# A change to a kernel

A Trainium2 kernel in Tile. Each change is traced through the code before it is run; then its result is given, and at the end why.

## The inputs

From the reference program:

~~~python
D_MODEL = 1024
BATCH = 1
SEQ = 1024
DEPTH = 1
N_MEM = 256
A_HEADS = 4
A_HEAD_DIM = 64
A_V_DIM = 2 * A_HEAD_DIM
B_GROUPS = ((128, 1), (512, 4), (2048, 16))
B_HEADS_PER_GROUP = 4
B_HEAD_DIM = 128
C_HEADS = 4
C_HEAD_DIM = 128
N_BRANCHES = 3
BRANCH_WIDTH = 512
D_FF = -(-8 * D_MODEL // (3 * 256)) * 256
Q_BLOCK = 128
EPS = 1e-6
ALIBI_MAX_BIAS = 8.0
A_QK_COLS = A_HEADS * 2 * A_HEAD_DIM
A_V_COLS = A_HEADS * A_V_DIM
B_COLS = len(B_GROUPS) * B_HEADS_PER_GROUP * B_HEAD_DIM
C_Q_COLS = C_HEADS * C_HEAD_DIM
IN_SIZES = (A_QK_COLS, A_QK_COLS, A_V_COLS, B_COLS, B_COLS, B_COLS, C_Q_COLS)
D_IN = sum(IN_SIZES)
DEPTH_2 = 2
MEM_LEN = 256
HEAD_DIM = 64
N_MIX_HEADS = D_MODEL // HEAD_DIM
N_MEM_HEADS = 4
N_TOK_HEADS = N_MIX_HEADS - N_MEM_HEADS
TOK_WIDTH = N_TOK_HEADS * HEAD_DIM
MEM_WIDTH = N_MEM_HEADS * HEAD_DIM
MIX_WIDTH = TOK_WIDTH + MEM_WIDTH
Q_LORA = 384
KV_LORA = 256
QK_NOPE = 64
QK_ROPE = 32
V_DIM = HEAD_DIM
QK_DIM = QK_NOPE + QK_ROPE
CONV_W = 4
def setup_inputs(seed=0):
    out = dict(first_inputs(seed))
    for name, value in second_inputs(seed + 1).items():
        if name != "x":
            out[name + "_2"] = value
    return out
def setup_inputs(seed=0):
    import zlib
    import numpy as np
    out = dict(_drawn_inputs(seed))
    spreads = {}
    factors = {'norm_mix': 3.367,
     'b_gate': 8.0,
     'a_q_norm': 5.952,
     'a_k_norm': 6.366,
     'a_lambda_k1': 8.0,
     'a_lambda_q2': 8.0,
     'a_subln': 6.578,
     'b_q_norm': 8.0,
     'b_k_norm': 8.0,
     'mem_norm': 8.0,
     'c_q_norm': 8.0,
     'c_k_norm': 8.0,
     'norm_ffn': 3.95,
     'mem_2': 3.108,
     'mla_q_norm_2': 8.0,
     'mla_w_uq_2': 2.713,
     'mla_kv_norm_2': 8.0,
     'lru_conv_b_2': 6.271,
     'lru_b_rgate_2': 64.0,
     'lru_b_igate_2': 64.0,
     'w_mem_kv_2': 2.995,
     'ln_g_2': 3.972,
     'ln_b_2': 3.506}
    for name, (base, spread) in spreads.items():
        noise = np.random.default_rng([zlib.crc32(name.encode()), seed]).standard_normal(out[name].shape)
        drawn = base * np.exp(spread * noise) if base else spread * noise
        out[name] = __import__('jax').numpy.asarray(drawn.astype(out[name].dtype))
    for name, factor in factors.items():
        out[name] = (out[name] * factor).astype(out[name].dtype)
    return out
~~~

## The kernel

This version passes the check below. Parts that the changes do not touch are left out, as marked.

~~~python
import math
from contextlib import contextmanager
from itertools import chain, islice
import concourse.bass as bass
import concourse.tile as tile
from concourse import mybir
from concourse.masks import make_identity
F32 = mybir.dt.float32
F32R = mybir.dt.float32r
F16 = mybir.dt.float16
I32 = mybir.dt.int32
AF = mybir.ActivationFunctionType
ALU = mybir.AluOpType
AX = mybir.AxisListType
PSUM = bass.MemoryType.PSUM
DRAM = bass.MemoryType.DRAM
P = 128
T = 1024
D = 1024
NTB = T // P
DFF = 2816
EPS = 1e-6
ALPHA = 4.0 ** 0.25
LAMBDA_INIT = 0.8 - 0.6 * math.exp(-0.3 * 0)
SLOPES_A = [2.0 ** (-8.0 * i / 4) for i in range(1, 5)]
SLOPES_B = [2.0 ** (-8.0 * i / 12) for i in range(1, 13)]
DILATION = [1, 4, 16]
MASKED = -(2.0 ** 100)
INV_FREQ = [
    float.fromhex(s)
    for s in (
        "0x1.0000000000000p+0", "0x1.1feb340000000p-1", "0x1.43d1360000000p-2", "0x1.6c310e0000000p-3",
        "0x1.99999a0000000p-4", "0x1.ccab860000000p-5", "0x1.030dc40000000p-5", "0x1.235a720000000p-6",
        "0x1.47ae140000000p-7", "0x1.7089380000000p-8", "0x1.9e7c6e0000000p-9", "0x1.d22a500000000p-10",
        "0x1.0624de0000000p-10", "0x1.26d42c0000000p-11", "0x1.4b96be0000000p-12", "0x1.74eea60000000p-13",
    )
]
def two_pi_parts(n, bits):
    from fractions import Fraction
    two_pi = Fraction(6283185307179586476925286766559005768394, 10 ** 39)
    parts = []
    for i in range(n):
        e = math.floor(math.log2(float(two_pi)))
        q = Fraction(2) ** (e - bits + 1)
        v = (two_pi // q) * q if i < n - 1 else Fraction(float(two_pi))
        parts.append(float(v))
        two_pi -= v
    return parts
class Kernel:
    def __init__(self, tc, ins, out):
        self.tc, self.nc, self.I, self.out = tc, tc.nc, ins, out
        self.n = 0
    BASE = {"wr": 2, "wh": 4, "wl": 4, "st1": 10, "st2": 8, "st4": 8, "st8": 4, "st8i": 1, "st12": 2, "lw": 1}
    PHASES = [
        {"pa": 9, "pe": 6, "px": 2, "hl": 2, "nm": 2, "sq": 2, "oa": 1, "bb": 1, "bst": 3, "bcs": 2, "gt": 2, "ev": 3},
        {"pa": 9, "pe": 8, "px": 4, "nm": 2, "sq": 1, "ev": 4},
        {"ct": 10, "u": 4, "hl": 8, "nm": 2, "ev": 2, "rp": 1, "kr": 2},
        {"pb": 8, "e": 2, "u": 4, "hl": 3, "nm": 2, "ev": 2, "av": 1},
        {"pb": 7, "u": 8, "gb": 2, "hl": 2, "nm": 4, "ev": 3, "bns": 2, "av": 1},
    ]
    BANKS = [
        {"mm": 3, "sc": 2, "tr": 2, "pv": 1},
        {"mm": 6, "tr": 2},
        {"mm": 5, "tr": 2, "pv": 1},
        {"mm": 1, "sc": 2, "tr": 2, "pv": 1},
        {"mm": 3, "sc": 1, "tr": 2, "pv": 1},
    ]
    @contextmanager
    def phase(self, i):
        with self.tc.tile_pool(name=f"p{i}", bufs=1) as self.work, self.tc.tile_pool(
            name=f"ps{i}", bufs=1, space=PSUM
        ) as self.psp:
            self.bufs, self.banks = self.PHASES[i], self.BANKS[i]
            yield
    def name(self, s):
        self.n += 1
        return f"{s}{self.n}"
    def sb(self, tag, shape, dtype=F32):
        pool, bufs = (self.base, self.BASE) if tag in self.BASE else (self.work, self.bufs)
        return pool.tile(list(shape), dtype, name=self.name(tag), tag=tag, bufs=bufs[tag])
    def pa(self, shape=(P, 1024), dtype=F32):
        return self.sb("pa", shape, dtype)
    def pb(self, shape=(P, 1024), dtype=F32):
        return self.sb("pb", shape, dtype)
    def pe(self, shape=(P, 1024), dtype=F32):
        return self.sb("pe", shape, dtype)
    def px(self, shape=(P, 1024), dtype=F32):
        return self.sb("px", shape, dtype)
    def hl(self):
        t = self.sb("hl", (P, 2, 512), F32R)
        return t, t[:, 0, :], t[:, 1, :]
    def ev(self, shape=(P, 512), dtype=F32):
        return self.sb("ev", shape, dtype)
    def t2(self, name):
        return self.tp.tile([P, 4, 512], F32R, name=self.name(name), tag="t2", bufs=8)
    def st(self, n):
        return self.sb(f"st{n}", (P, n))
    def ps(self, tag):
        return self.psp.tile([P, 512], F32, name=self.name(tag), tag=tag, bufs=self.banks[tag])
    def ps2(self, tag):
        return self.psp.tile([P, 1024], F32, name=self.name(tag), tag=tag, bufs=self.banks[tag])
    def scratch(self, shape, s="scr"):
        nm = self.name(s)
        return self.dram.tile(list(shape), F32, name=nm, tag=nm)
    def dma(self, out, in_):
        self.nc.sync.dma_start(out=out, in_=in_)
    def split(self, h, l, src, scale=None):
        nc = self.nc
        if scale is None:
            nc.scalar.copy(h, src)
            nc.vector.tensor_sub(l, src, h.bitcast(F32))
        else:
            nc.scalar.activation(out=h, in_=src, func=AF.Copy, scale=scale)
            nc.vector.scalar_tensor_tensor(
                out=l, in0=src, scalar=scale, in1=h.bitcast(F32), op0=ALU.mult, op1=ALU.subtract
            )
    def weights(self, parts, a, b):
        n = a * b
        ts = [self.sb(tag, (P, 1024), dt) for tag, dt in (("wr", F32), ("wh", F32R), ("wl", F32R))]
        raw, hi, lo = [t[:, :n].rearrange("p (a b) -> p a b", a=a) for t in ts]
        for dst, src in parts:
            self.dma(dst(raw), src)
        self.nc.scalar.copy(ts[1][:, :n], ts[0][:, :n])
        self.weight_lo.tensor_tensor(
            out=ts[2][:, :n], in0=ts[0][:, :n], in1=ts[1][:, :n].bitcast(F32), op=ALU.subtract
        )
        return hi, lo
    def slab(self, w, c0, n=128):
        k = w.shape[0] // P
        h, l = self.weights([(lambda t: t, w.rearrange("(k p) m -> p k m", p=P)[:, :, c0:c0 + n])], k, n)
        return [(h[:, i, :], l[:, i, :]) for i in range(k)]
    def pieces(self, w, c0, n):
        k = w.shape[0] // P
        out = []
        for i in range(0, k, 2):
            m = min(2, k - i)
            src = w[i * P:(i + m) * P, c0:c0 + n].rearrange("(k p) m -> p k m", p=P)
            h, l = self.weights([(lambda t: t, src)], m, n)
            out += [(h[:, j, :], l[:, j, :]) for j in range(m)]
        return out
    def mm3(self, out, pairs):
        terms = [t for (ah, al), (bh, bl) in pairs for t in ((ah, bh), (ah, bl), (al, bh))]
        self.mmf(out, terms)
    def mmw(self, out, pairs, side, first):
        if not first:
            return self.mm3(out, pairs)
        head, tail = [], []
        for (ah, al), (bh, bl) in pairs:
            head += [(ah, bh), (al, bh) if side else (ah, bl)]
            tail.append((ah, bl) if side else (al, bh))
        self.mmf(out, head + tail)
    def mmf(self, out, pairs, stop=True):
        n = len(pairs)
        for i, (a, b) in enumerate(pairs):
            self.nc.tensor.matmul(out, lhsT=a, rhs=b, start=(i == 0), stop=(stop and i == n - 1))
    def rstd(self, ss, n, d):
        nc = self.nc
        r = self.st(n)
        nc.gpsimd.tensor_scalar(r, ss, 1.0 / d, EPS, op0=ALU.mult, op1=ALU.add)
        nc.gpsimd.tensor_tensor(out=r, in0=r, in1=self.neghalf.to_broadcast([P, n]), op=ALU.pow)
        return r
    def row_rstd(self, x, d):
        ss = self.st(2)
        for i in range(2):
            junk = self.sb("sq", (P, 512))
            self.nc.scalar.activation(
                out=junk[:, :d // 2], in_=x[:, i * d // 2:(i + 1) * d // 2], func=AF.Square, accum_out=ss[:, i:i + 1]
            )
        s1 = self.st(1)
        self.nc.gpsimd.tensor_tensor(out=s1, in0=ss[:, 0:1], in1=ss[:, 1:2], op=ALU.add)
        return self.rstd(s1, 1, d)
    def transpose4(self, srcs, rows=P):
        ps = self.ps("tr")
        for j, s in enumerate(srcs):
            self.nc.tensor.transpose(ps[:rows, j * P:(j + 1) * P], s, self.ident)
        return ps
    def to_fm(self, src, dst, tb):
        for half in range(2):
            ps = self.transpose4([src[:, (half * 4 + j) * P:(half * 4 + j + 1) * P] for j in range(4)])
            v = ps.rearrange("p (c t) -> p c t", c=4)
            h, l = dst(half, tb)
            self.split(h, l, v)
    def constants(self):
        nc, c, I = self.nc, self.cst, self.I
        self.ident = c.tile([P, P], F32, name="ident")
        make_identity(nc, self.ident)
        self.neghalf = c.tile([P, 1], F32, name="neghalf")
        nc.gpsimd.memset(self.neghalf, -0.5)
        self.base_e = c.tile([P, 1], F32, name="base_e")
        nc.gpsimd.memset(self.base_e, math.e)
        self.ident_r = c.tile([P, P], F32R, name="ident_r")
        nc.vector.tensor_copy(self.ident_r, self.ident)
        m = self.ev((P, P))
        nc.gpsimd.memset(m, 0.0)
        nc.gpsimd.affine_select(
            out=m, in_=m, pattern=[[-1, P]], compare_op=ALU.is_ge, fill=MASKED, base=0, channel_multiplier=1
        )
        self.mask_r = c.tile([P, P], F32R, name="mask_r")
        nc.vector.tensor_copy(self.mask_r, m)
    def small_constants(self):
        nc, c, I = self.nc, self.cst, self.I
        lv = self.ev((P, 4, 64))
        for i, k in enumerate(("a_lambda_q1", "a_lambda_k1", "a_lambda_q2", "a_lambda_k2")):
            self.dma(lv[:, i, :], I[k][0:1, :].to_broadcast([P, 64]))
        prod = self.ev((P, 2, 64))
        for i in range(2):
            nc.vector.tensor_tensor(out=prod[:, i], in0=lv[:, 2 * i], in1=lv[:, 2 * i + 1], op=ALU.mult)
# ... lines 208 to 211 left out
        self.neglam = c.tile([P, 1], F32, name="neglam")
        nc.vector.tensor_sub(self.neglam, ex[:, 1:2], ex[:, 0:1])
        nc.vector.tensor_scalar(self.neglam, self.neglam, LAMBDA_INIT, None, op0=ALU.subtract)
        g = c.tile([P, 6], F32, name="gains")
# ... lines 216 to 220 left out
        self.gk = c.tile([P, 3], F32, name="gk")
# ... lines 222 to 226 left out
        self.g_sub = c.tile([P, 1], F32, name="g_sub")
        self.dma(self.g_sub, I["a_subln"].rearrange("o d -> d o"))
        nc.vector.tensor_scalar(self.g_sub, self.g_sub, 1.0 - LAMBDA_INIT, None, op0=ALU.mult)
        self.hb_gate = c.tile([P, 24], F32, name="hb_gate")
        self.dma(self.hb_gate, I["b_gate"].rearrange("o (c p) -> p (o c)", p=P))
        nc.vector.tensor_scalar(self.hb_gate, self.hb_gate, 0.5, None, op0=ALU.mult)
        self.gains_mla = c.tile([P, 5], F32, name="gains_mla")
        self.dma(self.gains_mla[:, 0:3], I["mla_q_norm_2"].rearrange("o (c p) -> p (o c)", p=P))
        self.dma(self.gains_mla[:, 3:5], I["mla_kv_norm_2"].rearrange("o (c p) -> p (o c)", p=P))
    def rope_tables(self):
        nc, c = self.nc, self.cst
        self.cos = c.tile([P, NTB, 16], F32, name="cos")
        self.sin2 = c.tile([P, NTB, 2, 16], F32, name="sin2")
        pi_ = self.sb("st8i", (P, NTB), I32)
        self.dma(pi_, self.I["positions_2"].rearrange("o (b p) -> p (o b)", p=P))
        pf = self.st(8)
        nc.vector.tensor_copy(pf, pi_)
        ang = self.ev((P, NTB, 16))
        for j in range(16):
            nc.vector.tensor_scalar(ang[:, :, j], pf, INV_FREQ[j], None, op0=ALU.mult)
        k = self.ev((P, NTB, 16))
        magic = 1.5 * 2.0 ** 23
        nc.vector.tensor_scalar(k, ang, 1.0 / (2.0 * math.pi), magic, op0=ALU.mult, op1=ALU.add)
# ... lines 250 to 259 left out
    def head_norm(self, ps, nh, hd):
        nc = self.nc
        sq = self.sb("sq", (P, 512))
        nc.scalar.activation(out=sq, in_=ps, func=AF.Square)
        ss = self.st(nh)
        nc.vector.tensor_reduce(out=ss, in_=sq.rearrange("p (h d) -> p h d", h=nh), axis=AX.X, op=ALU.add)
        r = self.rstd(ss, nh, hd)
        out = self.sb("nm", (P, 512))
        nc.vector.tensor_tensor(
            out=out.rearrange("p (h d) -> p h d", h=nh), in0=ps.rearrange("p (h d) -> p h d", h=nh),
            in1=r.unsqueeze(2).to_broadcast([P, nh, hd]), op=ALU.mult,
        )
        return out
    def mem_operand(self, src, gain):
        nc = self.nc
        ht = [self.pa((P, 4, 256), F32R) for _ in range(4)]
        for mb in range(2):
            m = self.pe()
            self.dma(m, src[mb * P:(mb + 1) * P, :])
            if gain is not None:
                r = self.row_rstd(m, D)
                xs = self.px()
                nc.vector.scalar_tensor_tensor(out=xs, in0=m, scalar=r, in1=gain, op0=ALU.mult, op1=ALU.mult)
                m = xs
            c = slice(mb * P, (mb + 1) * P)
            self.to_fm(m, lambda half, tb: (ht[half][:, :, c], ht[2 + half][:, :, c]), mb)
        return lambda k, c: (ht[k // 4][:, k % 4, c], ht[2 + k // 4][:, k % 4, c])
    def mem_kv(self):
        nc, I = self.nc, self.I
        gain = self.pa()
        self.dma(gain, I["mem_norm"][0:1, :].to_broadcast([P, D]))
        op = self.mem_operand(I["mem"][0], gain)
        self.ckT = self.scratch([P, 2, 4, 256], "ckT")
        self.cv = self.scratch([256, 2, 512], "cv")
        for part in range(2):
            w = self.pieces(I["w_mem_kv"][0], part * 512, 512)
            for mb in range(2):
                ps = self.ps("mm")
                c = slice(mb * P, (mb + 1) * P)
                self.mmw(ps, [(op(k, c), w[k]) for k in range(8)], 1, mb == 0)
                t, h, l = self.hl()
                if part == 0:
                    kn = self.head_norm(ps, 4, 128)
# ... lines 303 to 309 left out
    def mem_kv_2(self):
        I = self.I
# ... lines 312 to 314 left out
        full = slice(0, 256)
        for layer in range(2):
            w = I["w_mem_kv_2"][layer]
            for c in range(2):
                s = self.slab(w, c * P)
                ps = self.ps("mm")
                self.mm3(ps[:, :256], [(s[k], op(k, full)) for k in range(8)])
                t, h, l = self.hl()
                self.split(h[:, :256], l[:, :256], ps[:, :256])
                self.dma(
                    self.mk[layer][:, c * P:(c + 1) * P, :].rearrange("i p t -> p i t"), t[:, :, :256].bitcast(F32)
                )
            s = self.pieces(w, 256, 256)
            for mb in range(2):
                c = slice(mb * P, (mb + 1) * P)
                ps = self.ps("mm")
                self.mmw(ps[:, :256], [(op(k, c), s[k]) for k in range(8)], 1, mb == 0)
                t, h, l = self.hl()
                self.split(h[:, :256], l[:, :256], ps[:, :256])
                for i in range(2):
                    self.dma(self.mv[layer][c, :, i, :], t[:, i, :256].bitcast(F32).rearrange("p (h e) -> p h e", h=4))
    def make_hT(self):
        nc, I = self.nc, self.I
        self.hT = [self.tp.tile([P, 4, T], F32R, name=self.name("hT"), tag="t4", bufs=4) for _ in range(4)]
        gain = self.pa()
        for tb in range(NTB):
            c = slice(tb * P, (tb + 1) * P)
            x = self.pe()
            self.dma(x, I["x"][0, c, :])
            if tb == 0:
                self.dma(gain, I["norm_mix"][0:1, :].to_broadcast([P, D]))
            r = self.row_rstd(x, D)
            xs = self.px()
            nc.vector.scalar_tensor_tensor(out=xs, in0=x, scalar=r, in1=gain, op0=ALU.mult, op1=ALU.mult)
            self.to_fm(xs, lambda half, tb: (self.hT[half][:, :, c], self.hT[2 + half][:, :, c]), tb)
            if tb == 0:
                w = self.pieces(I["w_in"][0], 0, 512)
        return w
    def hT_lhs(self, k, tb, g):
        out = []
        for t in (self.hT[k // 4], self.hT[2 + k // 4]):
            t = t[:, k % 4, :]
            if g == 0:
                out.append(t[:, tb * P:(tb + 1) * P])
            elif g == 1:
                r, j = tb // 2, tb % 2
                out.append(t.rearrange("p (i r) -> p r i", r=4)[:, r, j * P:(j + 1) * P])
            else:
                out.append(t.rearrange("p (i r) -> p r i", r=8)[:, tb, :])
        return tuple(out)
    def hT_rhs(self, k, th):
        return tuple(t[:, k % 4, th * 512:(th + 1) * 512] for t in (self.hT[k // 4], self.hT[2 + k // 4]))
    def in_proj(self, c0, g, evac, w=None):
        w = w or self.pieces(self.I["w_in"][0], c0, 512)
        for tb in range(NTB):
            ps = self.ps("mm")
            self.mmw(ps, [(self.hT_lhs(k, tb, g), w[k]) for k in range(8)], 1, tb == 0)
            evac(tb, ps)
    def gates(self):
        nc, I = self.nc, self.I
        self.gate_s = [[self.scratch([P, 512], "gate") for _ in range(2)] for _ in range(24)]
        for c in range(24):
            w = self.slab(I["w_gate"][0], c * P)
            for th in range(2):
                ps = self.ps("mm")
                self.mmw(ps, [(w[k], self.hT_rhs(k, th)) for k in range(8)], 0, th == 0)
                t = self.sb("gt", (P, 512))
                nc.scalar.activation(out=t, in_=ps, func=AF.Tanh, scale=0.5, bias=self.hb_gate[:, c:c + 1])
                self.dma(self.gate_s[c][th], t)
            yield
    def evac_qk(self, dst, nh, hd, scale):
        def f(tb, ps):
            n = self.head_norm(ps, nh, hd)
            tp = self.transpose4([n[:, j * P:(j + 1) * P] for j in range(4)])
            t, h, l = self.hl()
            self.split(h, l, tp, scale=scale)
            for i in range(2):
                self.dma(
                    dst[:, i, :, tb * P:(tb + 1) * P].rearrange("h p t -> p h t"),
                    t[:, i, :].bitcast(F32).rearrange("p (h t) -> p h t", h=4),
                )
        return f
    def evac_v(self, dst):
        def f(tb, ps):
            t = self.ev()
            self.nc.vector.tensor_copy(t, ps)
            self.dma(dst[tb * P:(tb + 1) * P, :], t)
        return f
    def proj_a(self, w0):
        self.aq = self.scratch([4, 2, P, T], "aq")
        self.ak = self.scratch([4, 2, P, T], "ak")
        self.av = self.scratch([T, 512], "av")
        self.in_proj(0, 0, self.evac_qk(self.aq, 8, 64, None), w0)
        self.in_proj(512, 0, self.evac_qk(self.ak, 8, 64, self.gk[:, 0:1]))
        self.in_proj(1024, 0, self.evac_v(self.av))
    def attn_a(self):
# ... lines 411 to 420 left out
        for hd in range(4):
# ... lines 422 to 439 left out
            for th in range(2):
                o = self.sb("oa", (P, 4, P))
# ... lines 442 to 481 left out
                sq = self.sb("sq", (P, 4, P))
# ... lines 483 to 486 left out
                on = self.sb("nm", (P, 4, P))
# ... lines 488 to 490 left out
                yield
    def store_out(self, branch, chunk, th, src, scale):
        t, h, l = self.hl()
        self.split(h, l, src, scale=scale)
        self.dma(self.outT[branch][th][:, :, chunk, :], t.bitcast(F32))
    def proj_c(self):
        self.cq = self.scratch([4, 2, P, T], "cq")
        self.in_proj(6144, 0, self.evac_qk(self.cq, 4, 128, None))
    def softmax_rows(self, tiles, e, scale):
        nc = self.nc
        nm, l, r = self.st(4), self.st(4), self.st(4)
# ... lines 502 to 551 left out
            def f(tb, ps):
                n = self.head_norm(ps, 4, 128)
                tp = self.transpose4([n[:, j * P:(j + 1) * P] for j in range(4)])
                t = self.ev()
                if scale is None:
                    self.nc.scalar.copy(t, tp)
                else:
                    self.nc.scalar.activation(out=t, in_=tp, func=AF.Copy, scale=scale)
                self.dma(
                    dst[:, :, tb * P:(tb + 1) * P].rearrange("h p t -> p h t"), t.rearrange("p (h t) -> p h t", h=4)
                )
# ... lines 563 to 574 left out
        pattern, base = [([[0, 1], [1, 256]], -64), ([[-128, 2], [1, 256]], 0), ([[0, 1], [1, 128]], 0)][g]
# ... lines 576 to 588 left out
    def token_rows(self, ap, g, th):
        if g == 0:
            return ap[th * 512:(th + 1) * 512, :].rearrange("(t p) c -> p t c", p=P)
        if g == 1:
            return ap.rearrange("(j p r) c -> p r j c", p=P, r=4)[:, 2 * th:2 * th + 2]
        return ap.rearrange("(p r) c -> p r c", r=8)[:, 4 * th:4 * th + 4]
    def attn_b(self, g):
# ... lines 596 to 601 left out
        stats = self.sb("bst", (P, NTB, 4, 2))
# ... lines 603 to 605 left out
        for hd in range(4):
            slope = SLOPES_B[g * 4 + hd] * DILATION[g]
            bias = self.sb("bb", (P, n))
# ... lines 609 to 619 left out
            for th in range(2):
# ... lines 621 to 657 left out
                for t in range(4):
# ... lines 659 to 661 left out
                    elif g == 1:
                        ch = [tb // 2 * 2, tb // 2 * 2 + 1]
                    else:
                        ch = [tb]
                    self.mmf(pv[:, t * P:(t + 1) * P], [(pt[:, kc, t, :], v[:, c, :]) for kc, c in enumerate(ch)])
                o = self.sb("ev", (P, 4, P))
                nc.scalar.copy(o.rearrange("p a b -> p (a b)"), pv)
                rows = self.token_rows(ob[:, cols], g, th)
# ... lines 670 to 683 left out
    def combine_b(self):
        nc = self.nc
        for tb in range(NTB):
            rows = slice(tb * P, (tb + 1) * P)
            s = self.sb("bcs", (P, 3, 4, 2))
            og = []
            for g in range(3):
                self.dma(s[:, g].rearrange("p h s -> p (h s)"), self.b_out[g][1][rows])
            o01, o2 = self.pe((P, 2, 512)), self.ev()
            for g, o in enumerate((o01[:, 0, :], o01[:, 1, :], o2)):
                self.dma(o, self.b_out[g][0][rows])
                og.append(o)
            nm, l = s[:, :, :, 0], s[:, :, :, 1]
            mn = self.st(4)
            nc.vector.tensor_tensor(out=mn, in0=nm[:, 0], in1=nm[:, 1], op=ALU.min)
            nc.vector.tensor_tensor(out=mn, in0=mn, in1=nm[:, 2], op=ALU.min)
            w = self.sb("st12", (P, 3, 4))
            nc.vector.tensor_tensor(out=w, in0=nm, in1=mn.unsqueeze(1).to_broadcast([P, 3, 4]), op=ALU.subtract)
            nc.scalar.activation(out=w, in_=w, func=AF.Exp, scale=-1.0)
            wl = self.sb("st12", (P, 3, 4))
            nc.vector.tensor_tensor(out=wl, in0=w, in1=l, op=ALU.mult)
            den = self.st(4)
            nc.vector.tensor_tensor(out=den, in0=wl[:, 0], in1=wl[:, 1], op=ALU.add)
            nc.vector.tensor_tensor(out=den, in0=den, in1=wl[:, 2], op=ALU.add)
            nc.vector.reciprocal(den, den)
            nc.vector.tensor_tensor(out=w, in0=w, in1=den.unsqueeze(1).to_broadcast([P, 3, 4]), op=ALU.mult)
            v4 = lambda t: t.rearrange("p (h e) -> p h e", h=4)
            for g in range(3):
                eng = nc.gpsimd if g == 2 else nc.vector
                eng.tensor_tensor(
                    out=v4(og[g]), in0=v4(og[g]), in1=w[:, g].unsqueeze(2).to_broadcast([P, 4, P]), op=ALU.mult
                )
            nc.vector.tensor_tensor(out=og[0], in0=og[0], in1=og[1], op=ALU.add)
            nc.vector.tensor_tensor(out=og[0], in0=og[0], in1=og[2], op=ALU.add)
            tp = self.transpose4([og[0][:, j * P:(j + 1) * P] for j in range(4)])
            t, h, lo = self.hl()
            self.split(h, lo, tp)
            th, c = tb // 4, slice(tb % 4 * P, (tb % 4 + 1) * P)
# ... lines 722 to 726 left out
    def merge_and_out(self):
        nc, I = self.nc, self.I
        gain = self.pa()
        self.dma(gain, I["norm_ffn"][0:1, :].to_broadcast([P, D]))
        self.h2T, self.x1 = [], []
        for th in range(2):
            ops = []
            for b in range(3):
                if b == 1 and th == 1:
                    ts = [self.t2("outT") for _ in range(2)]
                    for i in range(2):
                        self.dma(ts[i].bitcast(F32), self.outT[b][th][:, i])
                    ops.append(lambda k, ts=ts: (ts[0][:, k, :], ts[1][:, k, :]))
                else:
                    ts = [(self.px if b == 2 else self.pe)((P, 2, 512), F32R) for _ in range(4)]
                    for i in range(2):
                        for j in range(2):
                            self.dma(ts[2 * i + j].bitcast(F32), self.outT[b][th][:, i, 2 * j:2 * j + 2])
                    ops.append(lambda k, ts=ts: (ts[k // 2][:, k % 2, :], ts[2 + k // 2][:, k % 2, :]))
            mh = [self.pa((P, 2, 512), F32R) for _ in range(8)]
            for oc in range(8):
                acc = None
                for b in range(3):
                    w = self.slab(I["w_branch"][0, b], oc * P)
                    ps = self.ps("mm")
                    self.mm3(ps, [(w[k], ops[b](k)) for k in range(4)])
                    g = self.ev()
                    self.dma(g, self.gate_s[b * 8 + oc][th])
                    nc.vector.scalar_tensor_tensor(out=g, in0=g, scalar=1.0, in1=ps, op0=ALU.add, op1=ALU.mult)
                    if acc is None:
                        acc = self.sb("nm", (P, 512))
                        first = g
                    elif b == 1:
# ... lines 760 to 762 left out
                self.split(mh[oc // 2][:, oc % 2, :], mh[4 + oc // 2][:, oc % 2, :], acc, scale=0.5)
            lhs = lambda k, t: (mh[k // 2][:, k % 2, t * P:(t + 1) * P], mh[4 + k // 2][:, k % 2, t * P:(t + 1) * P])
            x1 = [self.pe() for _ in range(4)]
            for t in range(4):
                self.dma(x1[t], I["x"][0, (th * 4 + t) * P:(th * 4 + t + 1) * P, :])
            hT = [self.t2("h2T") for _ in range(4)]
            for ch in range(2):
                w = self.pieces(I["w_out"][0], ch * 512, 512)
                for t in range(4):
                    ps = self.ps("mm")
                    self.mmw(ps, [(lhs(k, t), w[k]) for k in range(8)], 1, t == 0)
                    xc = x1[t][:, ch * 512:(ch + 1) * 512]
                    nc.vector.tensor_tensor(out=xc, in0=xc, in1=ps, op=ALU.add)
                    if ch == 1:
                        r = self.row_rstd(x1[t], D)
                        xs = self.px()
                        nc.vector.scalar_tensor_tensor(out=xs, in0=x1[t], scalar=r, in1=gain, op0=ALU.mult, op1=ALU.mult)
                        c = slice(t * P, (t + 1) * P)
                        self.to_fm(xs, lambda half, tb: (hT[half][:, :, c], hT[2 + half][:, :, c]), t)
            self.h2T.append(hT)
            self.x1 += x1
    def fm_rhs(self, x, k, th):
        t = x[th]
        return t[k // 4][:, k % 4, :], t[2 + k // 4][:, k % 4, :]
    def fm_lhs(self, x, k, tb):
        c = slice(tb % 4 * P, (tb % 4 + 1) * P)
        t = x[tb // 4]
        return t[k // 4][:, k % 4, c], t[2 + k // 4][:, k % 4, c]
    def ffn(self):
        nc, I = self.nc, self.I
        groups = [(0, 4), (4, 4), (8, 4), (12, 4), (16, 3), (19, 3)]
        self.xres = [self.scratch([P, D], "xres") for _ in range(NTB)]
        for gi, (c0, n) in enumerate(groups):
            acts = []
            for c in range(c0, c0 + n):
                wg = self.slab(I["w_ffn_gate"][0], c * P)
                wu = self.slab(I["w_ffn_up"][0], c * P)
                ah, al = self.pa(dtype=F32R), self.pa(dtype=F32R)
                for th in range(2):
                    pg, pu = self.ps("mm"), self.ps("mm")
                    self.mmw(pg, [(wg[k], self.fm_rhs(self.h2T, k, th)) for k in range(8)], 0, th == 0)
                    s = self.ev()
                    nc.scalar.activation(out=s, in_=pg, func=AF.Silu)
                    self.mmw(pu, [(wu[k], self.fm_rhs(self.h2T, k, th)) for k in range(8)], 0, th == 0)
# ... lines 807 to 811 left out
            if last:
                self.xT = [[self.t2("xT") for _ in range(4)] for _ in range(2)]
            for ch in range(2):
                w = self.pieces(I["w_ffn_down"][0, c0 * P:(c0 + n) * P], ch * 512, 512)
                for tb in range(NTB):
                    ps = self.ps("mm")
                    c = slice(tb * P, (tb + 1) * P)
                    self.mmw(ps, [((acts[k][0][:, c], acts[k][1][:, c]), w[k]) for k in range(n)], 1, tb == 0)
                    xc = self.x1[tb][:, ch * 512:(ch + 1) * 512]
                    nc.vector.tensor_tensor(out=xc, in0=xc, in1=ps, op=ALU.add)
                    if last and ch == 1:
                        self.finish_x(self.x1[tb], tb)
    def finish_x(self, x, tb):
        self.dma(self.xres[tb], x)
        hT, c = self.xT[tb // 4], slice(tb % 4 * P, (tb % 4 + 1) * P)
        self.to_fm(x, lambda half, _: (hT[half][:, :, c], hT[2 + half][:, :, c]), tb)
    def fm_proj(self, w, c0, evac, ths=(0, 1)):
        s = self.slab(w, c0)
        for th in ths:
            ps = self.ps("mm")
            self.mmw(ps, [(s[k], self.fm_rhs(self.xT, k, th)) for k in range(8)], 0, th == ths[0])
            evac(th, ps)
    def gate_2(self, w, c0, ths=(0, 1)):
        nc = self.nc
        for c in range(8):
            def f(th, ps, c=c):
                t = self.ev()
                nc.scalar.activation(out=t, in_=ps, func=AF.Tanh, scale=0.5)
                nc.vector.scalar_tensor_tensor(out=t, in0=t, scalar=1.0, in1=ps, op0=ALU.add, op1=ALU.mult)
                self.dma(self.sg[c][th], t)
            self.fm_proj(w, c0 + c * P, f, ths)
            yield
    def q_mem_2(self, w, c0, ths=(0, 1)):
        for c in range(2):
            def f(th, ps, c=c):
                t, h, l = self.hl()
                self.split(h, l, ps)
                self.dma(
                    self.qm[:, c * P:(c + 1) * P, th * 512:(th + 1) * 512].rearrange("i p t -> p i t"), t.bitcast(F32)
                )
            self.fm_proj(w, c0 + c * P, f, ths)
            yield
    def stacked_pv(self, es, v, kcs, dst):
        nc = self.nc
        pv = self.ps("pv")
        for i, (kc, t0) in enumerate(kcs):
            tp = self.ps("tr")
            for t in range(t0, 4):
                nc.tensor.transpose(tp[:, t * P:(t + 1) * P], es[t][:, kc * P:(kc + 1) * P], self.ident)
            _, ph, pl = self.hl()
            c = slice(t0 * P, 512)
            self.split(ph[:, c], pl[:, c], tp[:, c])
            nc.tensor.matmul(pv[:, c], lhsT=v[:, kc, :], rhs=ph[:, c], start=(i == 0), stop=False)
            nc.tensor.matmul(pv[:, c], lhsT=v[:, kc, :], rhs=pl[:, c], start=False, stop=(i == len(kcs) - 1))
        o = self.sb("av", (P, 512))
        nc.scalar.copy(o[0:64], pv[64:128])
        nc.vector.tensor_tensor(out=o[0:64], in0=o[0:64], in1=pv[0:64], op=ALU.add)
        self.dma(dst, o[0:64])
    def mem_attn_2(self, layer, th):
        nc = self.nc
        for hd in range(4):
            page, v = self.pb(dtype=F32R), self.sb("nm", (P, 2, P), F32R)
            q, k1, k2 = page[:, 0:512], page[:, 512:768], page[:, 768:1024]
            rows = slice(hd * 64, hd * 64 + 64)
            for i in range(2):
                half, other = slice(i * 64, i * 64 + 64), slice(64 - i * 64, 128 - i * 64)
                self.dma(q[half].bitcast(F32), self.qm[i, rows, th * 512:(th + 1) * 512])
                self.dma(k1[half].bitcast(F32), self.mk[layer][i, rows, :])
                self.dma(k2[other].bitcast(F32), self.mk[layer][i, rows, :])
            self.dma(
                v.bitcast(F32), self.mv[layer][:, hd].rearrange("(k p) i e -> p k (i e)", p=P)
            )
            ps = self.ps2("sc")
            for t in range(4):
                c = slice(t * P, (t + 1) * P)
                self.mmf(ps[:, t * 256:(t + 1) * 256], [(q[:, c], k1), (q[:, c], k2)])
            e = self.sb("u", (P, 4, 256))
            self.softmax_rows([ps], e, 64 ** -0.5)
            self.stacked_pv(
                [e[:, t, :] for t in range(4)], v, [(0, 0), (1, 0)],
                self.tok[6 + hd // 2][th][hd % 2 * 64:hd % 2 * 64 + 64, :],
            )
            yield
    def mix_out(self, layer, ths, tok, sg, xres, final):
        nc, I = self.nc, self.I
        if ths[0] == 0:
            self.gb = [self.sb("gb", (P, D)) for _ in range(2)]
            self.dma(self.gb[0], I["ln_g_2"][layer:layer + 1, :].to_broadcast([P, D]))
            self.dma(self.gb[1], I["ln_b_2"][layer:layer + 1, :].to_broadcast([P, D]))
        y, u = {}, {}
        order = (6, 7, 0, 1, 2, 3, 4, 5)
        for ch in range(2):
            w = None
            for th in ths:
                if ch == 0:
                    y[th] = [self.t2("y") for _ in range(4)]
                    for c in order:
                        a, b = self.ev(), self.sb("nm", (P, 512))
                        self.dma(a, tok[c][th])
                        self.dma(b, sg[c][th])
                        nc.vector.tensor_tensor(out=a, in0=a, in1=b, op=ALU.mult)
                        self.split(y[th][c // 4][:, c % 4, :], y[th][2 + c // 4][:, c % 4, :], a, scale=0.5)
                        yield
                    u[th] = [self.sb("u", (P, D)) for _ in range(4)]
                    for t in range(4):
                        self.dma(u[th][t], xres[th * 4 + t])
                w = w or self.pieces(I["w_out_2"][layer], ch * 512, 512)
                if ch == 1 and not final:
                    self.xT[th] = [self.t2("xT") for _ in range(4)]
                for t in range(4):
                    tb = th * 4 + t
                    ps = self.ps("mm")
                    c = slice(t * P, (t + 1) * P)
                    self.mmw(ps, [
                        ((y[th][k // 4][:, k % 4, c], y[th][2 + k // 4][:, k % 4, c]), w[k]) for k in order
                    ], 1, t == 0 and th == ths[0])
                    uc = u[th][t][:, ch * 512:(ch + 1) * 512]
                    nc.vector.scalar_tensor_tensor(out=uc, in0=uc, scalar=ALPHA, in1=ps, op0=ALU.mult, op1=ALU.add)
                    if ch == 1:
                        self.layer_norm(u[th][t])
                        if final:
                            self.dma(self.out[0, tb * P:(tb + 1) * P, :], u[th][t])
                        else:
                            self.finish_x(u[th][t], tb)
                    yield
    def layer_norm(self, u):
        nc = self.nc
        bs = self.sb("bns", (P, 2, nc.vector.BN_STATS_DIM))
        for i in range(2):
            nc.vector.bn_stats(out=bs[:, i, :], in_=u[:, i * 512:(i + 1) * 512])
        mv = self.st(2)
        nc.vector.bn_aggr(out=mv, in_=bs)
        r = self.rstd(mv[:, 1:2], 1, 1.0)
        nc.vector.tensor_scalar(u, u, mv[:, 0:1], r, op0=ALU.subtract, op1=ALU.mult)
        nc.vector.tensor_tensor(out=u, in0=u, in1=self.gb[0], op=ALU.mult)
        nc.gpsimd.tensor_tensor(out=u, in0=u, in1=self.gb[1], op=ALU.add)
    def rope(self, out, x, tb, nh):
        nc = self.nc
        halves = lambda t: t.rearrange("p h (a b) -> p h a b", a=2)
        cos = self.cos[:, tb].unsqueeze(1).unsqueeze(1).to_broadcast([P, nh, 2, 16])
        tmp = self.sb("rp", (P, nh, 32))
        for i in range(2):
            nc.vector.tensor_tensor(
                out=tmp[:, :, i * 16:i * 16 + 16], in0=x[:, :, 16 - i * 16:32 - i * 16],
                in1=self.sin2[:, tb, i].unsqueeze(1).to_broadcast([P, nh, 16]), op=ALU.mult,
            )
        nc.vector.tensor_tensor(out=halves(out), in0=halves(x), in1=cos, op=ALU.mult)
        nc.vector.tensor_tensor(out=out, in0=out, in1=tmp, op=ALU.add)
    def mla_in(self):
        nc, I = self.nc, self.I
        w_in = I["mla_w_in_2"][0]
        self.kr = self.scratch([2, 32, T], "kr")
        cT = [tuple(self.sb("ct", (P, T), F32R) for _ in range(2)) for _ in range(5)]
        for part, (c0, n, nch, g0) in enumerate(((0, 384, 3, 0), (384, 288, 2, 3))):
            w = self.pieces(w_in, c0, n)
            d = nch * P
            for th in range(2):
# ... lines 969 to 971 left out
                for t in range(4):
                    tb = th * 4 + t
                    ps = self.ps("mm")
                    self.mmw(ps[:, :n], [(self.fm_lhs(self.xT, k, tb), w[k]) for k in range(8)], 1, tb == 0)
                    sq = self.sb("nm", (P, 512))
                    ss = self.st(1)
                    nc.scalar.activation(out=sq[:, :d], in_=ps[:, :d], func=AF.Square, accum_out=ss)
                    r = self.rstd(ss, 1, d)
                    if t % 2 == 0:
# ... lines 981 to 983 left out
                    if part == 1:
                        kr = self.sb("kr", (P, 1, 32))
                        krs = self.sb("kr", (P, 1, 32))
                        nc.vector.tensor_copy(krs, ps[:, 256:288].unsqueeze(1))
                        self.rope(kr, krs, tb, 1)
                        nc.tensor.transpose(kps[0:32, t * P:(t + 1) * P], kr[:, 0, :], self.ident)
                cols = slice(th * 512, (th + 1) * 512)
                for j in range(nch):
# ... lines 992 to 994 left out
                if part == 1:
                    t_, h, l = self.hl()
                    self.split(h[0:32], l[0:32], kps[0:32])
                    self.dma(self.kr[:, :, cols].rearrange("i p t -> p i t"), t_[0:32].bitcast(F32))
        return cT
    def mla_qkv(self, cT):
        nc, I = self.nc, self.I
        self.qT = self.scratch([2, 12 * 96, T], "qT")
        self.kT = self.scratch([2, 12 * 64, T], "kT")
        self.vS = self.scratch([T, 12, 2, 64], "vS")
        lhs = lambda k, tb: tuple(t[:, tb * P:(tb + 1) * P] for t in cT[k])
        rhs = lambda k, th: tuple(t[:, th * 512:(th + 1) * 512] for t in cT[k])
        wkv = I["mla_w_ukv_2"][0].rearrange("(k p) (h c) -> p k h c", p=P, c=128)
        for pair in range(6):
            h_, l_ = self.weights(
                [((lambda t, k=k: t[:, k, :].rearrange("p (h c) -> p h c", h=2)), wkv[:, k, 2 * pair:2 * pair + 2, 0:64])
                 for k in range(2)], 2, 128)
            for th in range(2):
                ps = self.ps("mm")
                self.mmw(ps, [((h_[:, k, :], l_[:, k, :]), rhs(3 + k, th)) for k in range(2)], 0, th == 0)
                t, h, l = self.hl()
                self.split(h, l, ps)
                self.dma(
                    self.kT[:, pair * P:(pair + 1) * P, th * 512:(th + 1) * 512].rearrange("i p t -> p i t"), t.bitcast(F32)
                )
        for half in range(2):
            h_, l_ = self.weights(
                [((lambda t, k=k: t[:, k, :].rearrange("p (h c) -> p h c", h=6)), wkv[:, k, 6 * half:6 * half + 6, 64:128])
                 for k in range(2)], 2, 384)
            for tb in range(NTB):
                ps = self.ps("mm")
                self.mmw(ps[:, :384], [(lhs(3 + k, tb), (h_[:, k, :], l_[:, k, :])) for k in range(2)], 1, tb == 0)
                t, h, l = self.hl()
                self.split(h[:, :384], l[:, :384], ps[:, :384])
                for i in range(2):
# ... lines 1030 to 1033 left out
        for s in range(3):
            w = self.pieces(I["mla_w_uq_2"][0], s * 384, 384)
            for th in range(2):
                qs = []
# ... lines 1038 to 1048 left out
                for hh in range(4):
                    tp = self.transpose4([q[:, hh * 96:hh * 96 + 96] for q in qs], rows=96)
                    t_, h, l = self.hl()
                    self.split(h[0:96], l[0:96], tp[0:96], scale=96 ** -0.5)
                    hd = 4 * s + hh
# ... lines 1054 to 1057 left out
    def mla_attn(self, th):
        nc = self.nc
        nk = 512 * (th + 1)
        for hd in range(12):
            q = self.pb((P, 2, 512), F32R)[0:96]
            if th == 0:
                kk = self.pb((P, 2, 512), F32R)
                k = [kk[0:96, i, :] for i in range(2)]
            else:
                k = [self.pb(dtype=F32R)[0:96] for _ in range(2)]
            v = self.pb((P, nk // P, P), F32R)
            self.dma(
                q.bitcast(F32), self.qT[:, hd * 96:(hd + 1) * 96, th * 512:(th + 1) * 512].rearrange("i p t -> p i t")
            )
            for i in range(2):
                self.dma(k[i][0:64].bitcast(F32), self.kT[i, hd * 64:hd * 64 + 64, :nk])
                self.dma(k[i][64:96].bitcast(F32), self.kr[i, :, :nk])
            self.dma(v.bitcast(F32), self.vS[:nk, hd].rearrange("(k p) i e -> p k (i e)", p=P))
            es = []
            if th == 1:
                unit = self.sb("e", (P, 3328))
            for t in range(4):
# ... lines 1080 to 1085 left out
                else:
                    if t % 2 == 0:
                        ep = self.sb("u", (P, 2, 512))
                    e = ep[:, t % 2, :]
                if th == 1 or t % 2 == 0:
                    ps = self.ps2("sc")
                off = 0 if th == 1 else t % 2 * 512
# ... lines 1093 to 1115 left out
    def lru_constants(self):
        nc, I, c = self.nc, self.I, self.cst
        v6 = lambda ap: ap.rearrange("o (c p) -> p (o c)", p=P)
        self.cw = c.tile([P, 4, 6], F32, name="conv_w")
        for t in range(4):
            self.dma(self.cw[:, t, :], v6(I["lru_conv_w_2"][0, t:t + 1, :]))
        lc = c.tile([P, 6, 6], F32, name="lru_c")
# ... lines 1123 to 1127 left out
        x = lc[:, 3, :]
        w = self.sb("lw", (P, 4, 6))
        a, e, z, z2 = [w[:, i, :] for i in range(4)]
        nc.vector.scalar_tensor_tensor(out=a, in0=x, scalar=-1.0, in1=x, op0=ALU.mult, op1=ALU.min)
# ... lines 1132 to 1146 left out
        self.u_tail = c.tile([P, 6, 3], F32, name="u_tail")
        nc.vector.memset(self.u_tail, 0.0)
        self.h_tail = c.tile([P, 6], F32, name="h_tail")
# ... lines 1150 to 1160 left out
    def lru(self, th):
# ... lines 1162 to 1164 left out
        for c in range(6):
            col = slice(c, c + 1)
            page, page2 = self.pb(), self.pb()
            xc, dd, tau, ti, u = page[:, :512], page[:, 512:], page2[:, :512], page2[:, 512:], page2[:, 0:515]
            gw = self.sb("nm", (P, 4, P), F32R)
            self.dma(gw.bitcast(F32), self.gw[:, c])
            nc.gpsimd.tensor_copy(u[:, 0:3], self.u_tail[:, c, :])
            def f(th, ps):
                nc.scalar.copy(u[:, 3:515], ps)
                nc.scalar.activation(out=xc, in_=ps, func=AF.Identity, scale=self.cw[:, 3, col], bias=self.conv_b[:, col])
# ... lines 1175 to 1213 left out
    def run(self):
        tc, nc = self.tc, self.nc
        pool = lambda name, **k: tc.tile_pool(name=name, bufs=1, **k)
# ... lines 1217 to 1239 left out
    def interleave(self, *streams):
        live = [[g, n, 0] for g, n in streams]
        while live:
            s = min(live, key=lambda s: s[2] / s[1])
            s[2] += 1
            if next(s[0], self) is self:
                live.remove(s)
    def block_2(self):
        I = self.I
# ... lines 1249 to 1275 left out
_INS = [
# ... lines 1277 to 1283 left out
def kernel(**inputs):
# ... lines 1285 to 1289 left out
    for name in _INS:
        a = np.ascontiguousarray(inputs[name])
        arrays["in_" + name] = a
        aps[name] = nc.dram_tensor("in_" + name, a.shape, mybir.dt.from_np(a.dtype), kind="ExternalInput").ap()
    out = nc.dram_tensor("out_0", (1, T, D), F32, kind="ExternalOutput").ap()
# ... lines 1295 to 1299 left out
~~~

## The check

Each version is built for the chip and then run in the instruction-level simulator with its race detector on. The run must end, and the outputs must be finite and agree with the reference within bounds. A version can fail by a data race, a semaphore race, a deadlock, NaN or inf, wrong values, a read of memory that it has not written, or a refusal by the build. The simulator fills memory that was never written with NaN and refuses most reads of bytes that still belong to an earlier tile. Tile gives a tile its slot at its first write; tiles of one tag take their slots in the order in which the code first writes them, while other ready work may be reordered; a deadlock over slots is found when the kernel is built.

## Change 1, to the kernel above

~~~diff
--- before.py
+++ after.py
@@ -50,13 +50,13 @@
     def __init__(self, tc, ins, out):
         self.tc, self.nc, self.I, self.out = tc, tc.nc, ins, out
         self.n = 0
-    BASE = {"wr": 2, "wh": 4, "wl": 4, "st1": 10, "st2": 8, "st4": 8, "st8": 4, "st8i": 1, "st12": 2, "lw": 1}
+    BASE = {"wr": 3, "wh": 4, "wl": 4, "st1": 10, "st2": 8, "st4": 8, "st8": 4, "st8i": 1, "st12": 2, "lw": 1}
     PHASES = [
-        {"pa": 9, "pe": 6, "px": 2, "hl": 2, "nm": 2, "sq": 2, "oa": 1, "bb": 1, "bst": 3, "bcs": 2, "gt": 2, "ev": 3},
-        {"pa": 9, "pe": 8, "px": 4, "nm": 2, "sq": 1, "ev": 4},
-        {"ct": 10, "u": 4, "hl": 8, "nm": 2, "ev": 2, "rp": 1, "kr": 2},
-        {"pb": 8, "e": 2, "u": 4, "hl": 3, "nm": 2, "ev": 2, "av": 1},
-        {"pb": 7, "u": 8, "gb": 2, "hl": 2, "nm": 4, "ev": 3, "bns": 2, "av": 1},
+        {"pa": 9, "pe": 5, "px": 2, "hl": 2, "nm": 2, "sq": 2, "oa": 1, "bb": 1, "bst": 3, "bcs": 2, "gt": 2, "ev": 3},
+        {"pa": 9, "pe": 8, "px": 3, "nm": 2, "sq": 1, "ev": 4},
+        {"ct": 10, "u": 4, "hl": 7, "nm": 2, "ev": 2, "rp": 1, "kr": 2},
+        {"pb": 7, "e": 2, "u": 4, "hl": 3, "nm": 2, "ev": 2, "av": 1},
+        {"pb": 7, "u": 8, "gb": 2, "hl": 2, "nm": 2, "ev": 3, "bns": 2, "av": 1},
     ]
     BANKS = [
         {"mm": 3, "sc": 2, "tr": 2, "pv": 1},
@@ -114,14 +114,14 @@
             nc.vector.scalar_tensor_tensor(
                 out=l, in0=src, scalar=scale, in1=h.bitcast(F32), op0=ALU.mult, op1=ALU.subtract
             )
-    def weights(self, parts, a, b):
+    def weights(self, parts, a, b, eng=None):
         n = a * b
         ts = [self.sb(tag, (P, 1024), dt) for tag, dt in (("wr", F32), ("wh", F32R), ("wl", F32R))]
         raw, hi, lo = [t[:, :n].rearrange("p (a b) -> p a b", a=a) for t in ts]
         for dst, src in parts:
             self.dma(dst(raw), src)
         self.nc.scalar.copy(ts[1][:, :n], ts[0][:, :n])
-        self.weight_lo.tensor_tensor(
+        (eng or self.weight_lo).tensor_tensor(
             out=ts[2][:, :n], in0=ts[0][:, :n], in1=ts[1][:, :n].bitcast(F32), op=ALU.subtract
         )
         return hi, lo
@@ -129,13 +129,13 @@
         k = w.shape[0] // P
         h, l = self.weights([(lambda t: t, w.rearrange("(k p) m -> p k m", p=P)[:, :, c0:c0 + n])], k, n)
         return [(h[:, i, :], l[:, i, :]) for i in range(k)]
-    def pieces(self, w, c0, n):
+    def pieces(self, w, c0, n, eng=None):
         k = w.shape[0] // P
         out = []
         for i in range(0, k, 2):
             m = min(2, k - i)
             src = w[i * P:(i + m) * P, c0:c0 + n].rearrange("(k p) m -> p k m", p=P)
-            h, l = self.weights([(lambda t: t, src)], m, n)
+            h, l = self.weights([(lambda t: t, src)], m, n, eng)
             out += [(h[:, j, :], l[:, j, :]) for j in range(m)]
         return out
     def mm3(self, out, pairs):
@@ -915,7 +915,7 @@
                     u[th] = [self.sb("u", (P, D)) for _ in range(4)]
                     for t in range(4):
                         self.dma(u[th][t], xres[th * 4 + t])
-                w = w or self.pieces(I["w_out_2"][layer], ch * 512, 512)
+                w = w or self.pieces(I["w_out_2"][layer], ch * 512, 512, nc.vector)
                 if ch == 1 and not final:
                     self.xT[th] = [self.t2("xT") for _ in range(4)]
                 for t in range(4):
~~~

### Trace

1. The diff, hunk by hunk.
 - `BASE`: tag `wr` goes from 2 to 3 slots; a slot is (P, 1024) F32.
 - `PHASES[0]`: `pe` 6 to 5.
 - `PHASES[1]`: `px` 4 to 3.
 - `PHASES[2]`: `hl` 8 to 7.
 - `PHASES[3]`: `pb` 8 to 7.
 - `PHASES[4]`: `nm` 4 to 2.
 - `weights`: new argument `eng=None`; the subtract that writes `wl` runs on `(eng or self.weight_lo)`.
 - `pieces`: takes `eng` and passes it through.
 - `mix_out`: `pieces(I["w_out_2"]..., nc.vector)` puts that subtract on VectorE. No bank, semaphore or index changes by hand.

2. Space. `wr` gains 1024 x 4 = 4096 bytes per partition in the base pool, which lives beside every phase. Phase 0 gives back one `pe` slot, 4096. Phase 1 gives back one `px` slot: both (P, 1024) F32 and (P, 2, 512) F32R are 4096. Phase 2 gives back one `hl` slot, 2 x 512 x 4 = 4096. Phase 3 gives back one `pb` slot, 4096. Phase 4 gives back two `nm` slots of 512 x 4 = 2048, hence 4096. Growth is zero in each phase, so the build has no new reason to run out of room.

3. The `eng` argument. `slab` and the direct `weights` calls pass nothing, so they keep `self.weight_lo`. In `mix_out` the subtract reads `ts[0]` and `ts[1].bitcast(F32)`, both SBUF, and writes `ts[2]`, SBUF. Does VectorE accept two SBUF inputs here? The Trainium skill's VectorE page warns of inputs that start in different quadrants. Both tiles are full 128-partition tiles from partition 0, so that condition is absent. `ts[0]` is written by the DMAs and `ts[1]` by `scalar.copy` before the read, and Tile draws those edges. The arithmetic is the same fp32 subtract into F32R as `split` already performs on VectorE. Closed.

4. `wr` at 3. `weights` writes one raw tile, reads it in the copy and in the subtract, and nothing later. A third slot only lets a load start earlier. Closed.

5. `PHASES[4]`, `nm` at 2. `mix_out` takes one `b` per chunk and drops it after the multiply; `mem_attn_2` takes one `v` per head, read by the matmuls of `stacked_pv`; `lru` takes one `gw` per chunk. Could two live tiles block a third in the interleaved streams? `block_2` is partly left out, so which streams run together is not shown. Each printed user needs one tile at a time. No failure is shown by printed lines; left open.

6. `PHASES[3]`, `pb` at 7. For `th == 1`, `mla_attn` writes `q`, two `k` and `v`: four pages per head. `th == 0` uses three. `mem_attn_2` uses one page per head and `lru` two per chunk. With four pages for one head, three remain, so a head can complete; the fourth page of the next head waits on this head's reads, which do not need the next head. The printed allocation sites give no cycle.

7. `PHASES[2]`, `hl` at 7. The printed sites in `mla_in` and `mla_qkv` take one `hl` tile and split into it; where the store is printed, it comes at once. One live tile suffices at each of them. The omitted lines are not judged.

8. `PHASES[0]`, `pe` at 5. `mem_operand` holds one `m` per block, `make_hT` one `x` per token block, `combine_b` one `o01`. `attn_a` and `attn_b` are mostly left out, so their demand is not counted.

9. `PHASES[1]`, `px` at 3. The printed user is `merge_and_out`, whose tags `pa`, `pe`, `px`, `nm`, `sq`, `ev` are exactly the keys of `PHASES[1]`. For `b == 2` the line is `ts = [(self.px if b == 2 else self.pe)((P, 2, 512), F32R) for _ in range(4)]`: four tiles of tag `px`. The DMAs write ts[0], ts[1], ts[2], ts[3] in that order (`2 * i + j`). Three slots take ts[0], ts[1] and ts[2]; ts[3] needs one of them released.
 The 4 of the old table agrees with this demand. So does `pe` at 8 for th = 0: four tiles for b = 0 and four for b = 1.

10. When is a `px` slot released? `ops.append(lambda k, ts=ts: (ts[k // 2]..., ts[2 + k // 2]...))` is called inside `for oc in range(8)`.
 - oc = 0, b = 2: k = 0 and 1 read ts[0] and ts[2]; k = 2 and 3 read ts[1] and ts[3].
 - oc = 4: the same four tiles.
 - oc = 7: the same four, and these are the last reads.
 So ts[0], ts[1] and ts[2] are all live until the matmuls of oc = 7, while ts[3] is read already at oc = 0.

11. Might reordering free ts[0] first, by running the k = 0, 1 matmuls of every oc ahead? Each oc has its own b = 2 group in its own `ps("mm")` tile, and that tile cannot be released before its k = 2, 3 terms, which need ts[3]. Eight such groups would have to be open, but `BANKS[1]` gives `mm` 6. The weights bind sooner: each `slab` holds one `wh` and one `wl` tile, with 4 slots each, and the k = 2, 3 terms read the same tile as k = 0, 1. At most four b = 2 groups can therefore be open, so the reads of oc = 7 are never reached. The suspicion stands: ts[3] waits for oc = 7, oc = 7 waits for weight slots held by oc = 0, and oc = 0 waits for ts[3].

12. Could the phase index differ, since `run` is left out? If `merge_and_out` ran with `PHASES[0]`, `px` would be 2 and `pe` 5 against eight live `pe` tiles, which is worse. The other phases lack `px` altogether. The cycle holds under every index.

13. The later `xs = self.px()` needs one slot after these tiles and adds nothing. Weighing: the vector subtract and the byte balance close; phases 2 and 3 show no cycle, and phases 0 and 4 are open only in unseen lines. The `px` shortage is certain on every schedule, and as a cycle over slots it would be met while the kernel is built, before any value is computed. The forecast is a deadlock over the `px` slots.

Verdict before the run: it deadlocks (chance of passing: 2 in 100).

### Result

The version deadlocked.

~~~text
DeadlockException: Deadlock detected!
Tile px2278_10712 (needed by I-10716, InstDMACopy from kernel.py::106) is waiting for a slot of tag 'px' of pool 'p1' (bufs=3); all of that tag's slots are held by px2275_10709, px2276_10710, px2277_10711.
Tile pe2415_11293 (needed by I-11297, InstDMACopy from kernel.py::106) is waiting for a slot of tag 'pe' of pool 'p1' (bufs=8); all of that tag's slots are held by pe2267_10693, pe2268_10694, pe2269_10695, pe2270_10696, pe2271_10701, pe2272_10702, pe2273_10703, pe2274_10704.
Tile ev2334_10932 (needed by I-10933, InstDMACopy from kernel.py::106) is waiting for a slot of tag 'ev' of pool 'p1' (bufs=4); all of that tag's slots are held by ev2302_10790, ev2318_10861, ev2323_10886, ev2329_10909.
Tile nm2324_10889 (needed by I-10912, InstTensorTensor from kernel.py::760) is waiting for a slot of tag 'nm' of pool 'p1' (bufs=2); all of that tag's slots are held by nm2292_10747, nm2308_10818.
Tile wh2352_11010 (needed by I-11013, InstTensorCopy from kernel.py::123) is waiting for a slot of tag 'wh' of pool 'base' (bufs=4); all of that tag's slots are held by wh2299_10772, wh2315_10843, wh2331_10914, wh2347_10985.
Tile wr2367_11080 (needed by I-11083, InstDMACopy from kernel.py::106) is waiting for a slot of tag 'wr' of pool 'base' (bufs=3); all of that tag's slots are held by wr2351_11009, wr2357_11032, wr2362_11055.
If the tiles on a line above must be live at the same time, raise bufs= for their tag or give some of them another tag.
  line 1295, in kernel: with tile.TileContext(nc, schedule_with_timeline_sim=True) as tc:
~~~

## Trying a fix

Steps 9 to 11 found it: `px2278_10712` is ts[3], and `px2275_10709` to `px2277_10711` are the three tiles before it. The `wh` line shows the weight limit. A repair supplies four `px` slots and 4096 bytes elsewhere in `PHASES[1]`, keeping `wr` at 3.

~~~diff
--- before.py
+++ after.py
@@ -54,5 +54,5 @@
     PHASES = [
         {"pa": 9, "pe": 5, "px": 2, "hl": 2, "nm": 2, "sq": 2, "oa": 1, "bb": 1, "bst": 3, "bcs": 2, "gt": 2, "ev": 3},
-        {"pa": 9, "pe": 8, "px": 3, "nm": 2, "sq": 1, "ev": 4},
+        {"pa": 9, "pe": 8, "px": 4, "nm": 1, "sq": 1, "ev": 3},
         {"ct": 10, "u": 4, "hl": 7, "nm": 2, "ev": 2, "rp": 1, "kr": 2},
         {"pb": 7, "e": 2, "u": 4, "hl": 3, "nm": 2, "ev": 2, "av": 1},
~~~

Four `px` slots hold the four tiles of `b == 2`. One `nm` and one `ev` slot of 2048 bytes each pay for the fourth, so the space total is unchanged. `merge_and_out` holds one `acc` and at most two `ev` tiles, `first` and `g`; the printed part of `ffn` holds one `s`. The left-out lines may need more, and the first deadlock may hide one in phases 3 or 4. Those risks seem moderate. Chance of passing: 77 in 100.

The patched version passed the check.

The run confirms the patched version as a whole, left-out lines included, though not on a chip. The patch cures the fault for the check and keeps `wr` at 3, the `nc.vector` operand and the other cuts, none of them tested alone. It gives up one `nm` and one `ev` slot in `PHASES[1]`: with `nm` at 1, a new `acc` waits for the previous one's `split`.

## Why change 1 failed

The deciding rule comes from the code and the message: four simultaneously live tiles of one tag need four slots. Before the change `"px": 4` in the second `PHASES` row met that demand exactly, with no slot to spare. The `nc.vector` argument and the third `wr` slot have no part in the cycle, and both stay in the patched version.

On a chip. The build stops while the instructions are being ordered, so no program exists and nothing reaches a chip.

The trace in hindsight. The forecast was right. Steps 9 to 11 decided it, and the message's four held `wh` slots fit step 11's "At most four b = 2 groups can therefore be open".

Step 12 is false in "The cycle holds under every index": `PHASES[2]`, `[3]` and `[4]` have no `px` key, so the lookup would fail instead. The message's pool `p1` settles the index.

Steps 5 to 8 rested partly on left-out lines. The patched version keeps those cuts of `nm`, `pb`, `hl` and `pe` and passes, so none of them deadlocks there. It also builds with `wr` at 3 and the same space total in each phase, as step 2 forecast, and with the subtract on VectorE, as step 3 did.

To carry over. When a change lowers a tag's `bufs`, count the tiles of that tag that must be live at the same time, such as those that a later loop reads on every pass: here four `px` tiles live across all eight `oc` passes cannot share three slots.
